# A change to a kernel

A Trainium2 kernel in Tile. Each change is traced through the code before it is run; then its result is given, and at the end why.

## The inputs

From the reference program:

~~~python
D_MODEL = 1024
BATCH = 1
SEQ = 512
DEPTH = 1
CHUNK = 64
EPS = 1e-6
POOL_WINDOWS = (2, 4, 8, 16)
POOL_WIDTH = D_MODEL
POOL_GROUP = POOL_WIDTH // len(POOL_WINDOWS)
LRU_WIDTH = D_MODEL
LRU_BLOCKS = 16
LRU_BLOCK = LRU_WIDTH // LRU_BLOCKS
CONV_WIDTH = 4
LRU_C = 8.0
SB_HEADS = 8
SB_HEAD_DIM = 128
SB_WIDTH = SB_HEADS * SB_HEAD_DIM
Q_BLOCK = 128
N_BRANCH = 3
IN_COLS = POOL_WIDTH + LRU_WIDTH + 3 * SB_WIDTH + N_BRANCH * D_MODEL
D_FF = ((8 * D_MODEL + 3 * 256 - 1) // (3 * 256)) * 256
kernel_name = "hybrid_pool_rglru_stickbreak_block"
_drawn_inputs = setup_inputs
def setup_inputs(seed: int = 0) -> dict:
    key = jax.random.key(seed)
    ks = jax.random.split(key, 24)
    f32 = jnp.float32
    nrm = lambda k, shape, s: jax.random.normal(k, shape, f32) * s
    u = jax.random.uniform(ks[13], (DEPTH, LRU_WIDTH), f32, minval=0.9, maxval=0.999)
    p = u ** (1.0 / LRU_C)
    lru_lambda = jnp.log(p) - jnp.log1p(-p)
    return {
        "x": nrm(ks[0], (BATCH, SEQ, D_MODEL), 1.0),
        "norm_mix": 1.0 + nrm(ks[1], (DEPTH, D_MODEL), 0.02),
        "w_in": nrm(ks[2], (DEPTH, D_MODEL, IN_COLS), D_MODEL ** -0.5),
        "b_gate": nrm(ks[3], (DEPTH, N_BRANCH * D_MODEL), 0.01),
        "w_pool": nrm(ks[4], (DEPTH, len(POOL_WINDOWS), POOL_GROUP, POOL_GROUP), POOL_GROUP ** -0.5),
        "pool_scale": 1.0 + nrm(ks[5], (DEPTH, POOL_WIDTH), 0.1),
        "conv_w": nrm(ks[6], (DEPTH, CONV_WIDTH, LRU_WIDTH), CONV_WIDTH ** -0.5),
        "conv_b": nrm(ks[7], (DEPTH, LRU_WIDTH), 0.01),
        "w_rg": nrm(ks[8], (DEPTH, LRU_BLOCKS, LRU_BLOCK, LRU_BLOCK), LRU_BLOCK ** -0.5),
        "b_rg": nrm(ks[9], (DEPTH, LRU_WIDTH), 0.01),
        "w_ig": nrm(ks[10], (DEPTH, LRU_BLOCKS, LRU_BLOCK, LRU_BLOCK), LRU_BLOCK ** -0.5),
        "b_ig": nrm(ks[11], (DEPTH, LRU_WIDTH), 0.01),
        "lru_lambda": lru_lambda,
        "q_norm": 1.0 + nrm(ks[14], (DEPTH, SB_HEAD_DIM), 0.02),
        "k_norm": 1.0 + nrm(ks[15], (DEPTH, SB_HEAD_DIM), 0.02),
        "w_branch": nrm(ks[16], (DEPTH, N_BRANCH, D_MODEL, D_MODEL), D_MODEL ** -0.5),
        "w_out": nrm(ks[17], (DEPTH, D_MODEL, D_MODEL), D_MODEL ** -0.5),
        "norm_ffn": 1.0 + nrm(ks[18], (DEPTH, D_MODEL), 0.02),
        "w_ffn_gate": nrm(ks[19], (DEPTH, D_MODEL, D_FF), D_MODEL ** -0.5),
        "w_ffn_up": nrm(ks[20], (DEPTH, D_MODEL, D_FF), D_MODEL ** -0.5),
        "w_ffn_down": nrm(ks[21], (DEPTH, D_FF, D_MODEL), D_FF ** -0.5),
    }
def setup_inputs(seed=0):
    import zlib
    import numpy as np
    out = dict(_drawn_inputs(seed))
    spreads = {}
    factors = {'norm_mix': 3.849,
     'b_gate': 8.0,
     'b_rg': 56.405,
     'b_ig': 48.043,
     'q_norm': 8.0,
     'k_norm': 8.0,
     'norm_ffn': 4.571,
     'conv_b': 6.204}
    for name, (base, spread) in spreads.items():
        noise = np.random.default_rng([zlib.crc32(name.encode()), seed]).standard_normal(out[name].shape)
        drawn = base * np.exp(spread * noise) if base else spread * noise
        out[name] = __import__('jax').numpy.asarray(drawn.astype(out[name].dtype))
    for name, factor in factors.items():
        out[name] = (out[name] * factor).astype(out[name].dtype)
    return out
~~~

## The kernel

This version passes the check below.

~~~python
from contextlib import ExitStack
import concourse.bass as bass
import concourse.tile as tile
from concourse import mybir
from concourse.masks import make_identity
from concourse._compat import with_exitstack
F32 = mybir.dt.float32
F32R = mybir.dt.float32r
BF16 = mybir.dt.bfloat16
AF = mybir.ActivationFunctionType
ALU = mybir.AluOpType
AX = mybir.AxisListType
PSUM = bass.MemoryType.PSUM
P = 128
S = 512
D = 1024
KT = D // P
NS = S // P
DFF = 2816
NF = DFF // P
EPS = 1e-6
HD = 128
QSCALE = float(HD) ** -0.5
NEG = -1.0e30
VEC_SIZES = [
    ("norm_mix", 8), ("b_gate", 24), ("pool_scale", 8), ("conv_w", 32), ("conv_b", 8),
    ("b_rg", 8), ("b_ig", 8), ("lru_lambda", 8), ("q_norm", 1), ("k_norm", 1), ("norm_ffn", 8),
]
VOFF = {}
_o = 0
for _n, _s in VEC_SIZES:
    VOFF[_n] = _o
    _o += _s
NV = _o
ZSEG = {3: (0, 512), 0: (512, 128), 2: (640, 384), 1: (1024, 256)}
ZW = 1280
WTSEG = {0: (0, 0, 4), 1: (512, 1, 3), 3: (896, 2, 2), 2: (1152, 2, 2)}
WTW = 1408
@with_exitstack
def layer_kernel(ctx: ExitStack, tc: tile.TileContext, x, xt, vecs, w_in, w_pool, w_rg, w_ig,
                 w_branch, w_out, w_fg, w_fu, w_fd, out):
    nc = tc.nc
    act = nc.scalar.activation
    dve = nc.vector
    cst = ctx.enter_context(tc.tile_pool(name="cst", bufs=1))
    wp = ctx.enter_context(tc.tile_pool(name="wp", bufs=3))
    mp = ctx.enter_context(tc.tile_pool(name="mp", bufs=8))
    specs = []
    def cols(ap, k0, nk, c0, nc_):
        return ap[k0 * P:(k0 + nk) * P, c0:c0 + nc_].rearrange("(k p) c -> p k c", p=P)
    def add_chunk256(key, ap, c0):
        specs.append((key + (0,), cols(ap, 0, 4, c0, 256), 4, 256))
        specs.append((key + (1,), cols(ap, 4, 4, c0, 256), 4, 256))
    def add_qkv(g):
        for t in range(3):
            add_chunk256(("qkv", g, t), w_in, 2048 + t * 1024 + g * 256)
    def add_gate(br, c):
        add_chunk256(("gate", br, c), w_in, 5120 + br * 1024 + c * 256)
    def add_branch(br, c):
        add_chunk256(("br", br, c), w_branch[br], c * 256)
    def add_pool(g):
        add_chunk256(("pool", g), w_in, g * 256)
    def add_lru(c):
        add_chunk256(("lru", c), w_in, 1024 + c * 256)
    add_pool(0)
    add_pool(1)
    add_gate(0, 0)
    add_pool(2)
    add_gate(0, 1)
    add_pool(3)
    add_gate(0, 2)
    add_lru(0)
    add_branch(0, 0)
    add_gate(0, 3)
    for c in range(1, 4):
        add_lru(c)
        add_branch(0, c)
    add_qkv(0)
    for c in range(2):
        add_gate(1, c)
        add_branch(1, c)
    add_qkv(1)
    for c in range(2, 4):
        add_gate(1, c)
        add_branch(1, c)
    add_qkv(2)
    add_gate(2, 0)
    add_qkv(3)
    for c in range(1, 4):
        add_gate(2, c)
    for c in range(4):
        add_branch(2, c)
    for c in range(NF // 2):
        add_chunk256(("fg", c), w_fg, c * 256)
        add_chunk256(("fu", c), w_fu, c * 256)
    for e in range(2):
        for k in range(NF // 2):
            specs.append((("fd", e, k), cols(w_fd, 2 * k, 2, e * 512, 512), 2, 512))
    ready = {}
    state = {"i": 0}
    def load_split(src, shape, name, hl_alloc, dma_only=False):
        raw = wp.tile(shape, F32, tag="raw", name="raw" + name)
        nc.sync.dma_start(raw, src)
        hi, lo = hl_alloc(name)
        def split():
            act(hi, raw, AF.Copy)
            dve.tensor_tensor(lo, raw, hi.bitcast(F32), ALU.subtract)
        if dma_only:
            return hi, lo, split
        split()
        return hi, lo
    def emit_next():
        i = state["i"]
        if i >= len(specs):
            return
        key, src, a, b = specs[i]
        state["i"] = i + 1
        ready[key] = load_split(src, [P, a, b], str(i), lambda n: (
            wp.tile([P, a, b], F32R, tag="whi", name="whi" + n),
            wp.tile([P, a, b], F32R, tag="wlo", name="wlo" + n)))
    def weights(*key):
        while key not in ready:
            emit_next()
        while len(ready) < 3 and state["i"] < len(specs):
            emit_next()
        return ready.pop(key)
    def mm3(ps, lh, ll, rh, rl, start, stop):
        nc.tensor.matmul(ps, lh, rh, start=start, stop=False)
        nc.tensor.matmul(ps, lh, rl, start=False, stop=False)
        nc.tensor.matmul(ps, ll, rh, start=False, stop=stop)
    vt = cst.tile([P, NV], F32, tag="vt", name="vt")
    nc.sync.dma_start(vt, vecs)
    def vcol(name, i=0):
        o = VOFF[name] + i
        return vt[:, o:o + 1]
    idn = cst.tile([P, P], F32, tag="idn", name="idn")
    make_identity(nc, idn)
    ones = cst.tile([P, P], F32, tag="ones", name="ones")
    nc.gpsimd.memset(ones, 1.0)
    def rsqrt(y, ms, n, sfx):
        t = cst.tile([P, n], F32, tag="rsq" + sfx, name="rsq" + sfx)
        act(t, ms, AF.Ln)
        act(t, t, AF.Exp, scale=-0.5)
        dve.tensor_tensor(y, t, t, ALU.mult)
        dve.tensor_tensor(y, y, ms, ALU.mult)
        dve.tensor_scalar(y, y, -0.5, 1.5, ALU.mult, ALU.add)
        dve.tensor_tensor(y, y, t, ALU.mult)
    merged = []
    sp = ctx.enter_context(tc.tile_pool(name="sp", bufs=52))
    pmm = ctx.enter_context(tc.tile_pool(name="pmm", bufs=3, space=PSUM))
    def slot(name, dt=F32):
        return sp.tile([P, S], dt, tag="s", name=name)
    def slot_r(name):
        return slot(name, F32R)
    def split_hl(src, nm):
        h = slot_r(nm + "h")
        l = slot_r(nm + "l")
        act(h, src, AF.Copy)
        dve.tensor_tensor(l, src, h.bitcast(F32), ALU.subtract)
        return h, l
    bg = []
    def tick(n=1):
        for _ in range(n):
            if bg:
                bg.pop(0)()
    def chan_chunk(key, rhs, nticks=0):
        pss = [pmm.tile([P, S], F32, tag="mm", name="ps_" + "_".join(map(str, key)) + f"_{j}")
               for j in range(2)]
        for half in range(2):
            wh, wl = weights(*key, half)
            for j in range(2):
                for kk in range(4):
                    k = 4 * half + kk
                    cs = slice(j * P, (j + 1) * P)
                    mm3(pss[j], wh[:, kk, cs], wl[:, kk, cs], rhs[k][0], rhs[k][1],
                        k == 0, k == KT - 1)
                tick(nticks)
        return pss
    def merge(br, c, pss, gts):
        for j in range(2):
            if br == 0:
                m = mp.tile([P, S], F32, tag="m", name=f"m{c}{j}")
                dve.tensor_tensor(m, pss[j], gts[j], ALU.mult)
                merged.append(m)
            else:
                m = merged[2 * c + j]
                dve.tensor_tensor(gts[j], pss[j], gts[j], ALU.mult)
                dve.tensor_tensor(m, m, gts[j], ALU.add)
    with ExitStack() as mix:
        ap1 = mix.enter_context(tc.tile_pool(name="ap1", bufs=1))
        pz = mix.enter_context(tc.tile_pool(name="pz", bufs=1, space=PSUM))
        paux = mix.enter_context(tc.tile_pool(name="paux", bufs=2, space=PSUM))
        xta = ap1.tile([P, 4, S], F32, tag="qk", name="xta", bufs=1)
        xtb = [ap1.tile([P, 2, S], F32, tag="A", name=f"xtb{i}", bufs=2) for i in range(2)]
        xts = [xta[:, k, :] for k in range(4)] + [xtb[k // 2][:, k % 2, :] for k in range(4)]
        def load_xt(k):
            nc.sync.dma_start(xts[k], xt[k * P:(k + 1) * P, :])
        ht = []
        def make_h(k):
            hh = slot_r(f"hh{k}")
            hl = slot_r(f"hl{k}")
            gcol = vcol("norm_mix", k)
            act(hh, xts[k], AF.Copy, scale=gcol)
            dve.scalar_tensor_tensor(hl, xts[k], gcol, hh.bitcast(F32), ALU.mult, ALU.subtract)
            ht.append((hh, hl))
        emit_next()
        for k in range(4):
            load_xt(k)
            make_h(k)
        emit_next()
        for k in range(4, KT):
            load_xt(k)
            make_h(k)
        emit_next()
        idb = cst.tile([P, P], BF16, tag="idb", name="idb")
        make_identity(nc, idb)
        mask = cst.tile([P, P], BF16, tag="mask", name="mask")
        nc.gpsimd.memset(mask, 0.0)
        nc.gpsimd.affine_select(out=mask, in_=mask, compare_op=ALU.is_gt, fill=NEG, base=0,
                                pattern=[[-1, P]], channel_multiplier=1)
        invpos = cst.tile([P, 16], F32, tag="invpos", name="invpos")
        for i in range(16):
            nc.gpsimd.memset(invpos[:, i:i + 1], 1.0 / (i + 1))
        wth = ap1.tile([P, WTW], F32R, tag="wth", name="wth")
        wtl = ap1.tile([P, WTW], F32R, tag="wtl", name="wtl")
        zpad = slice(WTSEG[3][0], WTSEG[3][0] + P)
        nc.gpsimd.memset(wth[:, zpad].bitcast(F32), 0.0)
        nc.gpsimd.memset(wtl[:, zpad].bitcast(F32), 0.0)
        rx16 = cst.tile([P, 16], F32, tag="rx16", name="rx16")
        rx2 = cst.tile([P, 16], F32, tag="rx2", name="rx2")
        rx = cst.tile([P, NS], F32, tag="rx", name="rx")
        rb = ap1.tile([P, S], F32, tag="rb", name="rb")
        def input_rms():
            ssq = cst.tile([P, NS], F32, tag="ssqa", name="ssqa")
            ms = cst.tile([P, NS], F32, tag="msa", name="msa")
            xa = ap1.tile([P, 2, D], F32, tag="qk", name="xa", bufs=1)
            xb = [ap1.tile([P, D], F32, tag="A", name=f"xb{i}", bufs=2) for i in range(2)]
            for s, t in enumerate([xa[:, 0, :], xa[:, 1, :], xb[0], xb[1]]):
                nc.sync.dma_start(t, x[s * P:(s + 1) * P, :])
                act(t, t, AF.Square, accum_out=ssq[:, s:s + 1])
            dve.tensor_scalar(ms, ssq, 1.0 / D, EPS, ALU.mult, ALU.add)
            rsqrt(rx, ms, NS, "a")
            ps = paux.tile([P, S], F32, tag="aux", name="rbps")
            for s in range(NS):
                dg = slot(f"dg{s}")
                dve.tensor_scalar(dg[:, 0:P], idn, rx[:, s:s + 1], None, ALU.mult)
                nc.tensor.matmul(ps[:, s * P:(s + 1) * P], ones, dg[:, 0:P], start=True, stop=True)
            dve.tensor_copy(rb, ps)
            for t in range(2):
                for j in range(2):
                    dve.tensor_copy(rx16.rearrange("p (t s j) -> p t s j", t=2, j=2)[:, t, :, j], rx)
            dve.tensor_tensor(rx2, rx16, rx16, ALU.mult)
            dve.tensor_scalar(rx2, rx2, 1.0 / HD, None, ALU.mult)
        qg = cst.tile([P, 1], F32, tag="qg", name="qg")
        dve.tensor_scalar(qg, vcol("q_norm"), QSCALE, None, ALU.mult)
        lam = vt[:, VOFF["lru_lambda"]:VOFF["lru_lambda"] + 8]
        lt = [cst.tile([P, 8], F32, tag=f"lt{i}", name=f"lt{i}") for i in range(5)]
        nlam, eb, ex, s2, acc = lt
        dve.tensor_scalar(nlam, lam, -1.0, None, ALU.mult)
        dve.tensor_tensor(ex, nlam, lam, ALU.min)
        nc.gpsimd.memset(eb, 2.718281828459045)
        nc.gpsimd.tensor_tensor(ex, eb, ex, ALU.pow)
        dve.tensor_scalar(s2, ex, 2.0, None, ALU.add)
        dve.reciprocal(s2, s2)
        dve.tensor_tensor(ex, ex, s2, ALU.mult)
        dve.tensor_tensor(s2, ex, ex, ALU.mult)
        dve.tensor_scalar(acc, s2, 1.0 / 17, 1.0 / 15, ALU.mult, ALU.add)
        for n in (13, 11, 9, 7, 5, 3, 1):
            dve.tensor_tensor(acc, acc, s2, ALU.mult)
            dve.tensor_scalar(acc, acc, 1.0 / n, None, ALU.add)
        dve.tensor_tensor(acc, acc, ex, ALU.mult)
        dve.tensor_scalar(nlam, nlam, 0.0, 0.5, ALU.max, ALU.mult)
        dve.tensor_tensor(acc, acc, nlam, ALU.add)
        cpos = cst.tile([P, 8], F32, tag="cpos", name="cpos")
        cneg = cst.tile([P, 8], F32, tag="cneg", name="cneg")
        dve.tensor_scalar(cpos, acc, 8.0, None, ALU.mult)
        dve.tensor_scalar(cneg, acc, -16.0, None, ALU.mult)
        def tok_chunk(key, nticks=0):
            pss = [pmm.tile([P, 2, 256], F32, tag="mm", name="ps_" + "_".join(map(str, key)) + f"_{j}")
                   for j in range(2)]
            for half in range(2):
                wh, wl = weights(*key, half)
                for h in range(2):
                    for s in (2 * h, 2 * h + 1):
                        ts_ = slice(s * P, (s + 1) * P)
                        for kk in range(4):
                            k = 4 * half + kk
                            mm3(pss[h][:, s % 2, :], ht[k][0][:, ts_], ht[k][1][:, ts_],
                                wh[:, kk, :], wl[:, kk, :], k == 0 and s % 2 == 0,
                                k == KT - 1 and s % 2 == 1)
                    tick(nticks)
            return pss
        ypool = []
        pool_p = {}
        pool_w = {}
        def load_pool_weights(h):
            raw = wp.tile([P, 4, 256], F32, tag="raw", name=f"rawp{h}")
            nc.sync.dma_start(raw, w_pool[2 * h:2 * h + 2].rearrange("g (k p) c -> p (g k) c", p=P))
            hi = ap1.tile([P, 4, 256], F32R, tag="lhr", name=f"wph{h}", bufs=1)
            lo = ap1.tile([P, 4, 256], F32R, tag="llr", name=f"wpl{h}", bufs=1)
            act(hi, raw, AF.Copy)
            dve.tensor_tensor(lo, raw, hi.bitcast(F32), ALU.subtract)
            pool_w[h] = (hi, lo)
        def evac_u(ps, name):
            u = slot(name)
            act(u, ps, AF.Copy)
            return u
        def pool_mean(g, j, u):
            w = 2 << g
            dve.tensor_tensor(u, u, rb, ALU.mult)
            prev, sh = u, 1
            while sh < w:
                nxt = slot(f"pw{g}{j}{sh}")
                dve.tensor_copy(nxt[:, 0:sh], prev[:, 0:sh])
                dve.tensor_tensor(nxt[:, sh:], prev[:, sh:], prev[:, 0:S - sh], ALU.add)
                prev = nxt
                sh *= 2
            dve.scalar_tensor_tensor(prev[:, 0:w - 1], prev[:, 0:w - 1], float(w),
                                     invpos[:, 0:w - 1], ALU.mult, ALU.mult)
            dve.scalar_tensor_tensor(u, prev, 1.0 / w, u, ALU.mult, ALU.subtract)
            ph = slot_r(f"ph{g}{j}")
            pl = slot_r(f"pl{g}{j}")
            act(ph, u, AF.Copy)
            dve.tensor_tensor(pl, u, ph.bitcast(F32), ALU.subtract)
            pool_p.setdefault(g, []).append((ph, pl))
        def pool_back(g, j):
            wh, wl = pool_w[g // 2]
            hl = pool_p[g]
            ps = paux.tile([P, S], F32, tag="aux", name=f"pps{g}{j}")
            for kk in range(2):
                k = 2 * (g % 2) + kk
                cs = slice(j * P, (j + 1) * P)
                mm3(ps, wh[:, k, cs], wl[:, k, cs], hl[kk][0], hl[kk][1], kk == 0, kk == 1)
            yh = slot_r(f"yph{g}{j}")
            yl = slot_r(f"ypl{g}{j}")
            sc = vcol("pool_scale", 2 * g + j)
            act(yh, ps, AF.Copy, scale=sc)
            dve.scalar_tensor_tensor(yl, ps, sc, yh.bitcast(F32), ALU.mult, ALU.subtract)
            ypool.append((yh, yl))
        def pool_chunk(g):
            pss = chan_chunk(("pool", g), ht, 1)
            us = [evac_u(pss[j], f"up{g}{j}") for j in range(2)]
            for j in range(2):
                bg.append(lambda j=j, u=us[j]: pool_mean(g, j, u))
            for j in range(2):
                bg.append(lambda j=j: pool_back(g, j))
        def gate_evac(br, c, pss):
            gts = []
            for j in range(2):
                gt = slot(f"gt{br}{c}{j}")
                dve.tensor_tensor(gt, pss[j], rb, ALU.mult)
                act(gt, gt, AF.Sigmoid, bias=vcol("b_gate", 8 * br + 2 * c + j))
                gts.append(gt)
            return gts
        lw = []
        def load_lru_weights():
            for nm, src in (("r", w_rg), ("i", w_ig)):
                raw = wp.tile([P, 8, P], F32, tag="raw", name="rawl" + nm)
                nc.gpsimd.memset(raw, 0.0)
                bd = src.rearrange("(t two) i j -> two i t j", two=2)
                for two in range(2):
                    q = slice(64 * two, 64 * two + 64)
                    nc.sync.dma_start(raw[q, :, q], bd[two])
                hi = ap1.tile([P, 8, P], F32R, tag="lh" + nm, name="lh" + nm)
                lo = ap1.tile([P, 8, P], F32R, tag="ll" + nm, name="ll" + nm)
                act(hi, raw, AF.Copy)
                dve.tensor_tensor(lo, raw, hi.bitcast(F32), ALU.subtract)
                lw.append((hi, lo))
        lru = {}
        def lru_conv(ct, u):
            dve.tensor_tensor(u, u, rb, ALU.mult)
            xc = slot(f"xc{ct}")
            dve.tensor_scalar(xc, u, vcol("conv_w", 24 + ct), vcol("conv_b", ct), ALU.mult, ALU.add)
            for d in range(1, 4):
                dve.scalar_tensor_tensor(xc[:, d:], u[:, 0:S - d], vcol("conv_w", 8 * (3 - d) + ct),
                                         xc[:, d:], ALU.mult, ALU.add)
            xh = slot_r(f"xch{ct}")
            xl = slot_r(f"xcl{ct}")
            act(xh, xc, AF.Copy)
            dve.tensor_tensor(xl, xc, xh.bitcast(F32), ALU.subtract)
            lru[ct] = [xc, xh, xl]
        def lru_gates(ct):
            xc, xh, xl = lru[ct]
            res = []
            for (hi, lo), bn, nm in ((lw[0], "b_rg", "r"), (lw[1], "b_ig", "i")):
                ps = paux.tile([P, S], F32, tag="aux", name=f"lg{nm}{ct}")
                mm3(ps, hi[:, ct, :], lo[:, ct, :], xh, xl, True, True)
                t = slot(f"lt{nm}{ct}")
                act(t, ps, AF.Sigmoid, bias=vcol(bn, ct))
                res.append(t)
            r, ig = res
            dve.tensor_tensor(ig, ig, xc, ALU.mult)
            lru[ct] = [r, ig]
        def lru_tanh(cts):
            for ct in cts:
                t = slot(f"th{ct}")
                act(t, lru[ct][0], AF.Tanh, scale=cpos[:, ct:ct + 1])
                lru[ct].append(t)
        def lru_exp(cts):
            for ct in cts:
                r = lru[ct][0]
                act(r, r, AF.Exp, scale=cneg[:, ct:ct + 1])
        def lru_sqrt(cts):
            for ct in cts:
                s_ = slot(f"sq{ct}")
                act(s_, lru[ct][2], AF.Sqrt)
                lru[ct].append(s_)
        ylru = {}
        def lru_scan(ct):
            e, ix, t, s_ = lru.pop(ct)
            dve.scalar_tensor_tensor(t, e, 1.0, t, ALU.add, ALU.mult)
            dve.tensor_scalar(t, t, -1.0, 1.0, ALU.mult, ALU.add)
            dve.scalar_tensor_tensor(s_, t, 1.0, s_, ALU.add, ALU.mult)
            dve.tensor_tensor(s_, s_, ix, ALU.mult)
            h = slot(f"h{ct}")
            dve.tensor_tensor_scan(h, t, s_, 0.0, ALU.mult, ALU.add)
            ylru[ct] = h
        def lru_chunk(c):
            pss = chan_chunk(("lru", c), ht, 1)
            for j in range(2):
                u = evac_u(pss[j], f"lu{c}{j}")
                bg.append(lambda ct=2 * c + j, u=u: lru_conv(ct, u))
            for j in range(2):
                bg.append(lambda ct=2 * c + j: lru_gates(ct))
            cts = (2 * c, 2 * c + 1)
            for f in (lru_tanh, lru_exp, lru_sqrt):
                bg.append(lambda f=f: f(cts))
            for ct in cts:
                bg.append(lambda ct=ct: lru_scan(ct))
        g0 = {}
        def gate0(c):
            g0[c] = gate_evac(0, c, chan_chunk(("gate", 0, c), ht, 1))
        def branch0(c):
            merge(0, c, chan_chunk(("br", 0, c), ypool, 1), g0.pop(c))
        pool_chunk(0)
        load_pool_weights(0)
        input_rms()
        pool_chunk(1)
        gate0(0)
        bg.append(lambda: load_pool_weights(1))
        pool_chunk(2)
        gate0(1)
        pool_chunk(3)
        bg.append(load_lru_weights)
        gate0(2)
        lru_chunk(0)
        branch0(0)
        gate0(3)
        for c in range(1, 4):
            lru_chunk(c)
            branch0(c)
        ysb = {}
        ysb_hl = {}
        def qkv_group(g, nticks):
            qk = ap1.tile([P, 2, NS, 256], F32, tag="qk", name=f"qk{g}", bufs=1)
            ssq = ap1.tile([P, 16], F32, tag="assq", name=f"assq{g}", bufs=2)
            rs = ap1.tile([P, 16], F32, tag="ars", name=f"ars{g}", bufs=2)
            for t in range(2):
                pss = tok_chunk(("qkv", g, t), nticks)
                for h in range(2):
                    act(qk[:, t, 2 * h:2 * h + 2, :], pss[h], AF.Copy)
                    sq = slot(f"sq{g}{t}{h}")
                    act(sq, pss[h].rearrange("p a b -> p (a b)"), AF.Square)
                    dve.tensor_reduce(ssq[:, 8 * t + 4 * h:8 * t + 4 * h + 4],
                                      sq.rearrange("p (a b) -> p a b", b=HD), AX.X, ALU.add)
            dve.tensor_tensor(ssq, ssq, rx2, ALU.mult)
            dve.tensor_scalar(ssq, ssq, EPS, None, ALU.add)
            rsqrt(rs, ssq, 16, f"q{g}")
            dve.tensor_tensor(rs, rs, rx16, ALU.mult)
            pss = tok_chunk(("qkv", g, 2), nticks)
            v = []
            for h in range(2):
                vh = slot_r(f"v{g}{h}h")
                vl = slot_r(f"v{g}{h}l")
                for i in range(2):
                    rc = rx[:, 2 * h + i:2 * h + i + 1]
                    c = slice(256 * i, 256 * i + 256)
                    act(vh[:, c], pss[h][:, i, :], AF.Copy, scale=rc)
                    dve.scalar_tensor_tensor(vl[:, c], pss[h][:, i, :], rc, vh[:, c].bitcast(F32),
                                             ALU.mult, ALU.subtract)
                v.append((vh, vl))
            return qk, v, rs
        def head_tasks(g, j, qk, v, rs):
            h = 2 * g + j
            st = {}
            def scale():
                for t in range(2):
                    blk = qk[:, t, :, j * HD:(j + 1) * HD]
                    r = rs.rearrange("p (t s j) -> p t s j", t=2, j=2)[:, t, :, j:j + 1]
                    dve.tensor_tensor(blk, blk, r.to_broadcast([P, NS, HD]), ALU.mult)
            def trans():
                for t, gcol in ((0, qg), (1, vcol("k_norm"))):
                    pt = paux.tile([P, S], F32, tag="aux", name=f"pq{h}{t}")
                    for s in range(NS):
                        nc.tensor.transpose(pt[:, s * P:(s + 1) * P],
                                            qk[:, t, s, j * HD:(j + 1) * HD], idn)
                    a = slot_r(f"qkh{h}{t}")
                    b = slot_r(f"qkl{h}{t}")
                    act(a, pt, AF.Copy, scale=gcol)
                    dve.scalar_tensor_tensor(b, pt, gcol, a.bitcast(F32), ALU.mult, ALU.subtract)
                    st[t] = (a, b)
            def scores():
                z = pz.tile([P, 1536], F32, tag="z", name=f"z{h}")
                qh, ql = st[0]
                kh, kl = st[1]
                for i in (3, 0, 2, 1):
                    c0, n = ZSEG[i]
                    ii = slice(i * P, (i + 1) * P)
                    w = max(n, 256)
                    mm3(z[:, c0:c0 + w], qh[:, ii], ql[:, ii], kh[:, 0:w], kl[:, 0:w], True, False)
                    nc.tensor.matmul(z[:, c0 + n - P:c0 + n], idb, mask, start=False, stop=True)
                A = ap1.tile([P, ZW], F32, tag="A", name=f"A{h}", bufs=2)
                zz = z[:, 0:ZW]
                act(A, zz, AF.Abs)
                act(A, A, AF.Exp, scale=-1.0)
                act(A, A, AF.Ln, bias=1.0)
                dve.scalar_tensor_tensor(A, zz, 0.0, A, ALU.max, ALU.add)
                for c0, n in ZSEG.values():
                    seg = A[:, c0:c0 + n][:, ::-1]
                    dve.tensor_tensor_scan(seg, ones[:, 0:1].to_broadcast([P, n]), seg, 0.0,
                                           ALU.mult, ALU.add)
                dve.tensor_tensor(A, zz, A, ALU.subtract)
                st["A"] = A
            def expw():
                A = st["A"]
                act(A, A, AF.Exp)
            def wtrans():
                A = st["A"]
                for c0, blocks in ((0, [(i, 0) for i in range(4)]),
                                   (512, [(i, 1) for i in range(1, 4)]),
                                   (1024, [(3, 3), (2, 2), (3, 2)])):
                    pt = paux.tile([P, S], F32, tag="aux", name=f"pw{h}_{c0}")
                    for n, (i, k) in enumerate(blocks):
                        zc = ZSEG[i][0] + k * P
                        nc.tensor.transpose(pt[:, n * P:(n + 1) * P], A[:, zc:zc + P], idn)
                    n = len(blocks) * P
                    act(wth[:, c0:c0 + n], pt[:, 0:n], AF.Copy)
                    dve.tensor_tensor(wtl[:, c0:c0 + n], pt[:, 0:n], wth[:, c0:c0 + n].bitcast(F32),
                                      ALU.subtract)
            def yout():
                ps = paux.tile([P, S], F32, tag="aux", name=f"py{h}")
                for n, k in enumerate((0, 1, 2, 3)):
                    c0, q0, nq = WTSEG[k]
                    vh, vl = v[k // 2]
                    vs = slice((k % 2) * 256 + j * HD, (k % 2) * 256 + (j + 1) * HD)
                    ws = slice(c0, c0 + nq * P)
                    mm3(ps[:, q0 * P:], vh[:, vs], vl[:, vs], wth[:, ws], wtl[:, ws], n == 0, n == 3)
                if g < 2:
                    y = slot(f"ysb{h}")
                    dve.tensor_copy(y, ps)
                    ysb[h] = y
                else:
                    ysb_hl[h] = split_hl(ps, f"ys{h}")
            return scale, trans, scores, expw, wtrans, yout
        def queue_attention(g, *qkv):
            a, b = head_tasks(g, 0, *qkv), head_tasks(g, 1, *qkv)
            nop = lambda: None
            bg.extend([a[0], a[1], b[0], a[2], b[1], nop, nop, a[3], nop, a[4], b[2], a[5],
                       nop, nop, b[3], nop, b[4], nop, b[5]])
        def gate_branch(br, cs):
            for c in cs:
                gts = gate_evac(br, c, chan_chunk(("gate", br, c), ht, 1))
                merge(br, c, chan_chunk(("br", br, c), ylru_hl, 1), gts)
        queue_attention(0, *qkv_group(0, 1))
        ylru_hl = [split_hl(ylru.pop(ct), f"yl{ct}") for ct in range(KT)]
        gate_branch(1, (0, 1))
        queue_attention(1, *qkv_group(1, 1))
        gate_branch(1, (2, 3))
        queue_attention(2, *qkv_group(2, 1))
        def gate2(c, n=1):
            return gate_evac(2, c, chan_chunk(("gate", 2, c), ht, n))
        g2 = [gate2(0)]
        queue_attention(3, *qkv_group(3, 1))
        for h in range(4):
            bg.append(lambda h=h: ysb_hl.update({h: split_hl(ysb.pop(h), f"ys{h}")}))
        g2 += [gate2(1), gate2(2, 2), gate2(3, 3)]
        tick(len(bg))
    mt = []
    wo = {}
    def load_out(e):
        for kp in range(4):
            raw = wp.tile([P, 2, 512], F32, tag="raw", name=f"rawo{e}{kp}")
            nc.sync.dma_start(raw, cols(w_out, 2 * kp, 2, e * 512, 512))
            for i in range(2):
                wo[e, 2 * kp + i] = split_hl(raw[:, i, :], f"wo{e}{kp}{i}")
    for c in range(4):
        merge(2, c, chan_chunk(("br", 2, c), ysb_hl), g2[c])
        for j in range(2):
            mt.append(split_hl(merged[2 * c + j], f"mt{c}{j}"))
        if c == 1:
            load_out(0)
    load_out(1)
    with ExitStack() as ffn:
        hp = ffn.enter_context(tc.tile_pool(name="hp", bufs=16))
        tp = ffn.enter_context(tc.tile_pool(name="tp", bufs=6))
        pp = ffn.enter_context(tc.tile_pool(name="pp", bufs=5, space=PSUM))
        def scratch(name):
            return tp.tile([P, S], F32, tag="t", name=name)
        def h2_tile(name):
            return hp.tile([P, S], F32R, tag="h", name=name)
        x1 = [[None, None] for _ in range(NS)]
        ssq2 = cst.tile([P, NS, 2], F32, tag="ssqb", name="ssqb")
        ms2 = cst.tile([P, NS], F32, tag="msb", name="msb")
        rs2 = cst.tile([P, NS], F32, tag="rsb", name="rsb")
        h2 = [(h2_tile(f"h2h{k}"), h2_tile(f"h2l{k}")) for k in range(KT)]
        x1n = {}
        def out_proj(s):
            ts_ = slice(s * P, (s + 1) * P)
            for e in range(2):
                xr = scratch(f"xr{s}{e}")
                nc.sync.dma_start(xr, x[ts_, e * 512:(e + 1) * 512])
                ps = pmm.tile([P, S], F32, tag="mm", name=f"po{s}{e}")
                for k in range(KT):
                    wh, wl = wo[e, k]
                    mm3(ps, mt[k][0][:, ts_], mt[k][1][:, ts_], wh, wl, k == 0, k == KT - 1)
                t = mp.tile([P, S], F32, tag="m", name=f"x1{s}{e}")
                dve.tensor_tensor(t, ps, xr, ALU.add)
                x1[s][e] = t
                xn = scratch(f"xn{s}{e}")
                act(xn, t, AF.Square, accum_out=ssq2[:, s, e:e + 1])
                x1n[s, e] = xn
            c = slice(s, s + 1)
            dve.tensor_tensor(ms2[:, c], ssq2[:, s, 0:1], ssq2[:, s, 1:2], ALU.add)
            dve.tensor_scalar(ms2[:, c], ms2[:, c], 1.0 / D, EPS, ALU.mult, ALU.add)
            rsqrt(rs2[:, c], ms2[:, c], 1, f"b{s}")
            for e in range(2):
                dve.tensor_scalar(x1n[s, e], x1[s][e], rs2[:, c], None, ALU.mult)
        def h2_half(hf):
            hs = slice(256 * hf, 256 * hf + 256)
            for kp in range(KT // 2):
                pt = pp.tile([P, 2, 256], F32, tag="mm", name=f"pt2_{hf}{kp}")
                for i in range(2):
                    k = 2 * kp + i
                    for s in (2 * hf, 2 * hf + 1):
                        nc.tensor.transpose(pt[:, i, (s % 2) * P:(s % 2 + 1) * P],
                                            x1n[s, k // 4][:, (k % 4) * P:(k % 4 + 1) * P], idn)
                for i in range(2):
                    k = 2 * kp + i
                    gcol = vcol("norm_ffn", k)
                    hh, hl = h2[k]
                    act(hh[:, hs], pt[:, i, :], AF.Copy, scale=gcol)
                    dve.scalar_tensor_tensor(hl[:, hs], pt[:, i, :], gcol, hh[:, hs].bitcast(F32),
                                             ALU.mult, ALU.subtract)
        for s in range(NS):
            out_proj(s)
            if s == 2:
                h2_half(0)
        def tok_proj(key, e, nk, lhs, finish):
            pss = [(pmm if e == 1 and s < 3 else pp).tile([P, S], F32, tag="mm", name=f"po_{key}{e}{s}")
                   for s in range(NS)]
            for kc in range(nk // 2):
                wh, wl = weights(key, e, kc)
                for s in range(NS):
                    ts_ = slice(s * P, (s + 1) * P)
                    for kk in range(2):
                        k = 2 * kc + kk
                        mm3(pss[s], lhs[k][0][:, ts_], lhs[k][1][:, ts_], wh[:, kk, :], wl[:, kk, :],
                            k == 0, k == nk - 1)
            for s in range(NS):
                finish(e, s, pss[s])
        acts = []
        for c in range(NF // 2):
            pss = {}
            for nm in ("fg", "fu"):
                pss[nm] = [(pmm if nm == "fg" else pp).tile([P, S], F32, tag="mm", name=f"p{nm}{c}{j}")
                           for j in range(2)]
                split = c == 0 and nm == "fg"
                ww = {}
                for hf in range(2 if split else 1):
                    hs = slice(256 * hf, 256 * hf + 256) if split else slice(0, S)
                    for half in range(2):
                        if hf == 0:
                            ww[half] = weights(nm, c, half)
                        wh, wl = ww[half]
                        for j in range(2):
                            cs = slice(j * P, (j + 1) * P)
                            for kk in range(4):
                                k = 4 * half + kk
                                mm3(pss[nm][j][:, hs], wh[:, kk, cs], wl[:, kk, cs],
                                    h2[k][0][:, hs], h2[k][1][:, hs], k == 0, k == KT - 1)
                    if split and hf == 0:
                        h2_half(1)
            for j in range(2):
                sg = scratch(f"sg{c}{j}")
                act(sg, pss["fg"][j], AF.Silu)
                dve.tensor_tensor(sg, sg, pss["fu"][j], ALU.mult)
                h = slot_r(f"ah{c}{j}")
                l = slot_r(f"al{c}{j}")
                act(h, sg, AF.Copy)
                dve.tensor_tensor(l, sg, h.bitcast(F32), ALU.subtract)
                acts.append((h, l))
        def finish_out(e, s, ps):
            o = scratch(f"o{e}{s}")
            dve.tensor_tensor(o, ps, x1[s][e], ALU.add)
            nc.sync.dma_start(out[s * P:(s + 1) * P, e * 512:(e + 1) * 512], o)
        for e in range(2):
            tok_proj("fd", e, NF, acts, finish_out)
_INS = ["x", "xt", "vecs", "w_in", "w_pool", "w_rg", "w_ig", "w_branch", "w_out",
        "w_ffn_gate", "w_ffn_up", "w_ffn_down"]
def kernel(**inputs):
    import numpy as _np
    import concourse.bacc as _bacc
    import concourse.tile as _tile
    from concourse import mybir as _mybir
    from concourse.bass_utils import run_bass_kernel_spmd as _run
    nc = _bacc.Bacc("TRN2", target_bir_lowering=False, num_devices=1)
    lay = {n: inputs[n][0] for n in _INS if n not in ("xt", "vecs")}
    lay["xt"] = inputs["x"][0].T
    lay["vecs"] = _np.concatenate([inputs[n].reshape(-1, P) for n, _ in VEC_SIZES]).T
    arrays, args = {}, []
    for name in _INS:
        a = _np.ascontiguousarray(lay[name])
        arrays[f"in_{name}_dram"] = a
        args.append(nc.dram_tensor(f"in_{name}_dram", a.shape, _mybir.dt.from_np(a.dtype),
                                   kind="ExternalInput").ap())
    o = nc.dram_tensor("out_0_dram", (1, S, D), F32, kind="ExternalOutput").ap()
    with _tile.TileContext(nc) as tc:
        layer_kernel(tc, *args, o[0])
    r = _run(nc, [arrays], core_ids=[0])
    return r.results[0]["out_0_dram"]
~~~

## The check

Each version is built for the chip and then run in the instruction-level simulator with its race detector on. The run must end, and the outputs must be finite and agree with the reference within bounds. A version can fail by a data race, a semaphore race, a deadlock, NaN or inf, wrong values, a read of memory that it has not written, or a refusal by the build. The simulator fills memory that was never written with NaN and refuses most reads of bytes that still belong to an earlier tile. Tile gives a tile its slot at its first write; tiles of one tag take their slots in the order in which the code first writes them, while other ready work may be reordered; a deadlock over slots is found when the kernel is built. The race detector takes semaphore waits and drains, with what follows from them, as order. Queue order serves between TensorE's matmuls and transposes, except in the row-tile case below; on another engine it does not order a compute instruction's write after an earlier compute instruction's read, whatever the distance. It also counts as data races, when nothing orders them, two engines on one PSUM bank and 32-partition quadrant, reads included; two matmuls from different row tiles of one tiling mode into one bank and quadrant; and two Pool instructions in which different Q7 cores both read or both write the same 16 partitions, the cores being counted from each operand's start partition. A wait on an engine's compute instruction covers its earlier compute instructions. Most reads of SBUF or PSUM bytes last written under another tensor's name are refused, padding included.

## Change 1, to the kernel above

~~~diff
--- before.py
+++ after.py
@@ -32,10 +32,10 @@
     VOFF[_n] = _o
     _o += _s
 NV = _o
-ZSEG = {3: (0, 512), 0: (512, 128), 2: (640, 384), 1: (1024, 256)}
-ZW = 1280
-WTSEG = {0: (0, 0, 4), 1: (512, 1, 3), 3: (896, 2, 2), 2: (1152, 2, 2)}
-WTW = 1408
+ZSEG = {3: (0, 0, 512), 0: (1, 0, 128), 2: (1, 128, 384), 1: (1, 512, 256)}
+ZW = (512, 768)
+WTSEG = {0: (0, 0, 0), 1: (1, 0, 1), 3: (2, 0, 2), 2: (2, 256, 2)}
+WTW = (512, 384, 512)
 @with_exitstack
 def layer_kernel(ctx: ExitStack, tc: tile.TileContext, x, xt, vecs, w_in, w_pool, w_rg, w_ig,
                  w_branch, w_out, w_fg, w_fu, w_fd, out):
@@ -115,6 +115,16 @@
             return
         key, src, a, b = specs[i]
         state["i"] = i + 1
+        if i == 0:
+            hi = wp.tile([P, a, b], F32R, tag="whi", name="whi0")
+            lo = wp.tile([P, a, b], F32R, tag="wlo", name="wlo0")
+            raw = wp.tile([P, a, b], F32, tag="raw", name="raw0")
+            state["first"] = lambda c: (
+                nc.sync.dma_start(raw[:, c, :], src[:, c, :]),
+                act(hi[:, c, :], raw[:, c, :], AF.Copy),
+                dve.tensor_tensor(lo[:, c, :], raw[:, c, :], hi[:, c, :].bitcast(F32), ALU.subtract))
+            ready[key] = hi, lo
+            return
         ready[key] = load_split(src, [P, a, b], str(i), lambda n: (
             wp.tile([P, a, b], F32R, tag="whi", name="whi" + n),
             wp.tile([P, a, b], F32R, tag="wlo", name="wlo" + n)))
@@ -137,8 +147,13 @@
     make_identity(nc, idn)
     ones = cst.tile([P, P], F32, tag="ones", name="ones")
     nc.gpsimd.memset(ones, 1.0)
+    def use_log_exp():
+        if state.get("act") != "log_exp":
+            tc.keep_in_program_order(nc.scalar.preload_act_table_set("natural_log_exp_and_others"))
+            state["act"] = "log_exp"
     def rsqrt(y, ms, n, sfx):
         t = cst.tile([P, n], F32, tag="rsq" + sfx, name="rsq" + sfx)
+        use_log_exp()
         act(t, ms, AF.Ln)
         act(t, t, AF.Exp, scale=-0.5)
         dve.tensor_tensor(y, t, t, ALU.mult)
@@ -190,9 +205,12 @@
         ap1 = mix.enter_context(tc.tile_pool(name="ap1", bufs=1))
         pz = mix.enter_context(tc.tile_pool(name="pz", bufs=1, space=PSUM))
         paux = mix.enter_context(tc.tile_pool(name="paux", bufs=2, space=PSUM))
-        xta = ap1.tile([P, 4, S], F32, tag="qk", name="xta", bufs=1)
-        xtb = [ap1.tile([P, 2, S], F32, tag="A", name=f"xtb{i}", bufs=2) for i in range(2)]
-        xts = [xta[:, k, :] for k in range(4)] + [xtb[k // 2][:, k % 2, :] for k in range(4)]
+        def staging(nm):
+            a = ap1.tile([P, 4, S], F32, tag="qk", name=nm, bufs=1)
+            return [a[:, k, :] for k in range(4)] + [
+                ap1.tile([P, S], F32, tag=t, name=f"{nm}{t}{i}", bufs=2)
+                for t in ("A0", "A1") for i in range(2)]
+        xts = staging("xt")
         def load_xt(k):
             nc.sync.dma_start(xts[k], xt[k * P:(k + 1) * P, :])
         ht = []
@@ -205,6 +223,8 @@
             ht.append((hh, hl))
         emit_next()
         for k in range(4):
+            if k % 2 == 0:
+                state["first"](slice(k, k + 2))
             load_xt(k)
             make_h(k)
         emit_next()
@@ -221,25 +241,26 @@
         invpos = cst.tile([P, 16], F32, tag="invpos", name="invpos")
         for i in range(16):
             nc.gpsimd.memset(invpos[:, i:i + 1], 1.0 / (i + 1))
-        wth = ap1.tile([P, WTW], F32R, tag="wth", name="wth")
-        wtl = ap1.tile([P, WTW], F32R, tag="wtl", name="wtl")
-        zpad = slice(WTSEG[3][0], WTSEG[3][0] + P)
-        nc.gpsimd.memset(wth[:, zpad].bitcast(F32), 0.0)
-        nc.gpsimd.memset(wtl[:, zpad].bitcast(F32), 0.0)
+        wth = [ap1.tile([P, w], F32R, tag=f"wth{i}", name=f"wth{i}") for i, w in enumerate(WTW)]
+        wtl = [ap1.tile([P, w], F32R, tag=f"wtl{i}", name=f"wtl{i}") for i, w in enumerate(WTW)]
+        nc.gpsimd.memset(wth[2][:, 0:P].bitcast(F32), 0.0)
+        nc.gpsimd.memset(wtl[2][:, 0:P].bitcast(F32), 0.0)
         rx16 = cst.tile([P, 16], F32, tag="rx16", name="rx16")
         rx2 = cst.tile([P, 16], F32, tag="rx2", name="rx2")
         rx = cst.tile([P, NS], F32, tag="rx", name="rx")
         rb = ap1.tile([P, S], F32, tag="rb", name="rb")
         def input_rms():
-            ssq = cst.tile([P, NS], F32, tag="ssqa", name="ssqa")
+            ssq = cst.tile([P, NS, 2], F32, tag="ssqa", name="ssqa")
             ms = cst.tile([P, NS], F32, tag="msa", name="msa")
-            xa = ap1.tile([P, 2, D], F32, tag="qk", name="xa", bufs=1)
-            xb = [ap1.tile([P, D], F32, tag="A", name=f"xb{i}", bufs=2) for i in range(2)]
-            for s, t in enumerate([xa[:, 0, :], xa[:, 1, :], xb[0], xb[1]]):
-                nc.sync.dma_start(t, x[s * P:(s + 1) * P, :])
-                act(t, t, AF.Square, accum_out=ssq[:, s:s + 1])
-            dve.tensor_scalar(ms, ssq, 1.0 / D, EPS, ALU.mult, ALU.add)
+            for n, t in enumerate(staging("xs")):
+                sj, ej = divmod(n, 2)
+                nc.sync.dma_start(t, x[sj * P:(sj + 1) * P, ej * 512:(ej + 1) * 512])
+                act(t, t, AF.Square, accum_out=ssq[:, sj, ej:ej + 1])
+            dve.tensor_tensor(ms, ssq[:, :, 0], ssq[:, :, 1], ALU.add)
+            dve.tensor_scalar(ms, ms, 1.0 / D, EPS, ALU.mult, ALU.add)
             rsqrt(rx, ms, NS, "a")
+            bg.extend([lambda: None, rms_broadcast])
+        def rms_broadcast():
             ps = paux.tile([P, S], F32, tag="aux", name="rbps")
             for s in range(NS):
                 dg = slot(f"dg{s}")
@@ -349,6 +370,7 @@
             for j in range(2):
                 gt = slot(f"gt{br}{c}{j}")
                 dve.tensor_tensor(gt, pss[j], rb, ALU.mult)
+                state["act"] = "sigmoid"
                 act(gt, gt, AF.Sigmoid, bias=vcol("b_gate", 8 * br + 2 * c + j))
                 gts.append(gt)
             return gts
@@ -392,6 +414,7 @@
             dve.tensor_tensor(ig, ig, xc, ALU.mult)
             lru[ct] = [r, ig]
         def lru_tanh(cts):
+            state["act"] = "lru"
             for ct in cts:
                 t = slot(f"th{ct}")
                 act(t, lru[ct][0], AF.Tanh, scale=cpos[:, ct:ct + 1])
@@ -451,7 +474,8 @@
             branch0(c)
         ysb = {}
         ysb_hl = {}
-        def qkv_group(g, nticks):
+        def qkv_group(g):
+            nticks = 1
             qk = ap1.tile([P, 2, NS, 256], F32, tag="qk", name=f"qk{g}", bufs=1)
             ssq = ap1.tile([P, 16], F32, tag="assq", name=f"assq{g}", bufs=2)
             rs = ap1.tile([P, 16], F32, tag="ars", name=f"ars{g}", bufs=2)
@@ -467,19 +491,20 @@
             dve.tensor_scalar(ssq, ssq, EPS, None, ALU.add)
             rsqrt(rs, ssq, 16, f"q{g}")
             dve.tensor_tensor(rs, rs, rx16, ALU.mult)
+            v = []
+            queue_attention(g, qk, v, rs)
             pss = tok_chunk(("qkv", g, 2), nticks)
-            v = []
             for h in range(2):
                 vh = slot_r(f"v{g}{h}h")
                 vl = slot_r(f"v{g}{h}l")
                 for i in range(2):
-                    rc = rx[:, 2 * h + i:2 * h + i + 1]
+                    act(vh[:, 256 * i:256 * i + 256], pss[h][:, i, :], AF.Copy,
+                        scale=rx[:, 2 * h + i:2 * h + i + 1])
+                for i in range(2):
                     c = slice(256 * i, 256 * i + 256)
-                    act(vh[:, c], pss[h][:, i, :], AF.Copy, scale=rc)
-                    dve.scalar_tensor_tensor(vl[:, c], pss[h][:, i, :], rc, vh[:, c].bitcast(F32),
-                                             ALU.mult, ALU.subtract)
+                    dve.scalar_tensor_tensor(vl[:, c], pss[h][:, i, :], rx[:, 2 * h + i:2 * h + i + 1],
+                                             vh[:, c].bitcast(F32), ALU.mult, ALU.subtract)
                 v.append((vh, vl))
-            return qk, v, rs
         def head_tasks(g, j, qk, v, rs):
             h = 2 * g + j
             st = {}
@@ -499,81 +524,85 @@
                     act(a, pt, AF.Copy, scale=gcol)
                     dve.scalar_tensor_tensor(b, pt, gcol, a.bitcast(F32), ALU.mult, ALU.subtract)
                     st[t] = (a, b)
-            def scores():
-                z = pz.tile([P, 1536], F32, tag="z", name=f"z{h}")
+            def scores(a):
+                z = pz.tile([P, 512 * (a + 1)], F32, tag=f"z{a}", name=f"z{h}_{a}")
                 qh, ql = st[0]
                 kh, kl = st[1]
-                for i in (3, 0, 2, 1):
-                    c0, n = ZSEG[i]
+                for i in ((3,), (0, 2, 1))[a]:
+                    _, c0, n = ZSEG[i]
                     ii = slice(i * P, (i + 1) * P)
                     w = max(n, 256)
                     mm3(z[:, c0:c0 + w], qh[:, ii], ql[:, ii], kh[:, 0:w], kl[:, 0:w], True, False)
                     nc.tensor.matmul(z[:, c0 + n - P:c0 + n], idb, mask, start=False, stop=True)
-                A = ap1.tile([P, ZW], F32, tag="A", name=f"A{h}", bufs=2)
-                zz = z[:, 0:ZW]
+                A = ap1.tile([P, ZW[a]], F32, tag=f"A{a}", name=f"A{h}_{a}", bufs=2)
+                zz = z[:, 0:ZW[a]]
                 act(A, zz, AF.Abs)
+                use_log_exp()
                 act(A, A, AF.Exp, scale=-1.0)
                 act(A, A, AF.Ln, bias=1.0)
                 dve.scalar_tensor_tensor(A, zz, 0.0, A, ALU.max, ALU.add)
-                for c0, n in ZSEG.values():
-                    seg = A[:, c0:c0 + n][:, ::-1]
-                    dve.tensor_tensor_scan(seg, ones[:, 0:1].to_broadcast([P, n]), seg, 0.0,
-                                           ALU.mult, ALU.add)
+                for t, c0, n in ZSEG.values():
+                    if t == a:
+                        seg = A[:, c0:c0 + n][:, ::-1]
+                        dve.tensor_tensor_scan(seg, ones[:, 0:1].to_broadcast([P, n]), seg, 0.0,
+                                               ALU.mult, ALU.add)
                 dve.tensor_tensor(A, zz, A, ALU.subtract)
-                st["A"] = A
+                st["A", a] = A
             def expw():
-                A = st["A"]
-                act(A, A, AF.Exp)
+                for a in range(2):
+                    A = st["A", a]
+                    act(A, A, AF.Exp)
             def wtrans():
-                A = st["A"]
-                for c0, blocks in ((0, [(i, 0) for i in range(4)]),
-                                   (512, [(i, 1) for i in range(1, 4)]),
-                                   (1024, [(3, 3), (2, 2), (3, 2)])):
-                    pt = paux.tile([P, S], F32, tag="aux", name=f"pw{h}_{c0}")
-                    for n, (i, k) in enumerate(blocks):
-                        zc = ZSEG[i][0] + k * P
-                        nc.tensor.transpose(pt[:, n * P:(n + 1) * P], A[:, zc:zc + P], idn)
-                    n = len(blocks) * P
-                    act(wth[:, c0:c0 + n], pt[:, 0:n], AF.Copy)
-                    dve.tensor_tensor(wtl[:, c0:c0 + n], pt[:, 0:n], wth[:, c0:c0 + n].bitcast(F32),
-                                      ALU.subtract)
+                for n, (c0, blocks) in enumerate(((0, [(i, 0) for i in range(4)]),
+                                                  (0, [(i, 1) for i in range(1, 4)]),
+                                                  (P, [(3, 3), (2, 2), (3, 2)]))):
+                    pt = paux.tile([P, S], F32, tag="aux", name=f"pw{h}_{n}")
+                    for m, (i, k) in enumerate(blocks):
+                        a, zc, _ = ZSEG[i]
+                        zc += k * P
+                        nc.tensor.transpose(pt[:, m * P:(m + 1) * P], st["A", a][:, zc:zc + P], idn)
+                    w = len(blocks) * P
+                    act(wth[n][:, c0:c0 + w], pt[:, 0:w], AF.Copy)
+                    dve.tensor_tensor(wtl[n][:, c0:c0 + w], pt[:, 0:w],
+                                      wth[n][:, c0:c0 + w].bitcast(F32), ALU.subtract)
             def yout():
                 ps = paux.tile([P, S], F32, tag="aux", name=f"py{h}")
                 for n, k in enumerate((0, 1, 2, 3)):
-                    c0, q0, nq = WTSEG[k]
+                    t, c0, q0 = WTSEG[k]
                     vh, vl = v[k // 2]
                     vs = slice((k % 2) * 256 + j * HD, (k % 2) * 256 + (j + 1) * HD)
-                    ws = slice(c0, c0 + nq * P)
-                    mm3(ps[:, q0 * P:], vh[:, vs], vl[:, vs], wth[:, ws], wtl[:, ws], n == 0, n == 3)
+                    ws = slice(c0, c0 + (4 - q0) * P)
+                    mm3(ps[:, q0 * P:], vh[:, vs], vl[:, vs], wth[t][:, ws], wtl[t][:, ws],
+                        n == 0, n == 3)
                 if g < 2:
                     y = slot(f"ysb{h}")
                     dve.tensor_copy(y, ps)
                     ysb[h] = y
                 else:
                     ysb_hl[h] = split_hl(ps, f"ys{h}")
-            return scale, trans, scores, expw, wtrans, yout
+            return scale, trans, lambda: scores(0), lambda: scores(1), expw, wtrans, yout
         def queue_attention(g, *qkv):
             a, b = head_tasks(g, 0, *qkv), head_tasks(g, 1, *qkv)
             nop = lambda: None
-            bg.extend([a[0], a[1], b[0], a[2], b[1], nop, nop, a[3], nop, a[4], b[2], a[5],
-                       nop, nop, b[3], nop, b[4], nop, b[5]])
+            bg.extend([a[0], a[1], b[0], a[2], a[3], b[1], nop, a[4], b[2], a[5], b[3], a[6],
+                       nop, b[4], nop, b[5], nop, b[6]])
         def gate_branch(br, cs):
             for c in cs:
                 gts = gate_evac(br, c, chan_chunk(("gate", br, c), ht, 1))
                 merge(br, c, chan_chunk(("br", br, c), ylru_hl, 1), gts)
-        queue_attention(0, *qkv_group(0, 1))
+        qkv_group(0)
         ylru_hl = [split_hl(ylru.pop(ct), f"yl{ct}") for ct in range(KT)]
         gate_branch(1, (0, 1))
-        queue_attention(1, *qkv_group(1, 1))
+        qkv_group(1)
         gate_branch(1, (2, 3))
-        queue_attention(2, *qkv_group(2, 1))
+        qkv_group(2)
         def gate2(c, n=1):
             return gate_evac(2, c, chan_chunk(("gate", 2, c), ht, n))
         g2 = [gate2(0)]
-        queue_attention(3, *qkv_group(3, 1))
+        qkv_group(3)
         for h in range(4):
             bg.append(lambda h=h: ysb_hl.update({h: split_hl(ysb.pop(h), f"ys{h}")}))
-        g2 += [gate2(1), gate2(2, 2), gate2(3, 3)]
+        g2 += [gate2(1), gate2(2), gate2(3, 2)]
         tick(len(bg))
     mt = []
     wo = {}
~~~

### Trace

1. Hunks in order.
   - `ZSEG`, `ZW`, `WTSEG`, `WTW` become split by tile: indices only.
   - `emit_next` loads chunk 0 in two pieces through `state["first"]`: tags raw, whi, wlo.
   - `use_log_exp` adds an activation table preload on ScalarE.
   - `staging` replaces xta/xtb and xa/xb: tags qk, A0, A1.
   - `wth`/`wtl` become three tiles each, with two memsets.
   - `input_rms` uses `ssq` [128,4,2], then queues `[lambda: None, rms_broadcast]` on `bg`. The writes of `rb`, `rx16` and `rx2` move into `rms_broadcast`.
   - `state["act"]` markers are added in `gate_evac` and `lru_tanh`.
   - `qkv_group` calls `queue_attention` before the v chunk, and the v evacuation is regrouped.
   - `scores` splits into two PSUM tiles z0 and z1, with A0 and A1 in SBUF. `expw`, `wtrans` and `yout` follow, and the task list and tick counts change.

2. Chunk 0. `emit_next()` with i=0 makes the tiles, stores the lambda and fills `ready[key]`. In the k loop, k=0 writes columns 0:2 and k=2 writes 2:4 of raw, hi and lo. All four k planes are written before `pool_chunk(0)` reads them. The lambda evaluates DMA, then Copy, then subtract, in that order. Closed.

3. Space. A: before, 2 x 1280 x 4 = 10240 bytes. After, 2 x 512 x 4 + 2 x 768 x 4 = 10240 bytes. wth: 512+384+512 = 1408, as before. `ssqa` grows from 16 to 32 bytes. PSUM: z0 one bank, z1 two, paux two, pmm three, eight in all. Closed by the sum.

4. Staging. Each call writes qk (4 x 512) and four [128,512] tiles, A0 twice and A1 twice with bufs=2. The A1 slot is sized to 768. For x, n=0..7 gives sj=0..3 and ej=0,1: n=0 is row block 0 columns 0:512, n=5 is block 2 columns 512:1024, n=7 is block 3 columns 512:1024. The eight `accum_out` columns are all written before `ms` reads them. Closed.

5. Scores. Tile a=0: i=3 writes 0:512, one bank. Tile a=1: i=0 writes 0:256 (w=256) and mask 0:128. i=2 then starts at 128 and writes 128:512. Its `start=True` clears the bank's bits and overwrites 128:512, after group 0 has ended. This agrees with the Trainium skill's PSUM page, where the clear touches bits and not data. i=1 writes 512:768 in the second bank. `zz` reads 0:768, all written. Closed.

6. wtrans. n=2 writes wth[2] 128:512 from (3,3),(2,2),(3,2), and the memset wrote 0:128. `yout` k=3 reads wth[2] 0:256 (zero, then (3,3)) into output columns 256:512. k=2 reads 256:512. k=1 reads 384 columns into 128:512. The widths match q0. Closed.

7. Does `yout` run before `v` is filled? The list `v` is passed by reference. `tok_chunk` ticks 2 halves x 2 h = 4 times after the queue is extended, so with an empty queue it pops a[0], a[1], b[0], a[2]. a[6] sits at index 11. Closed by the count.

8. Deferred broadcast: is `rb` written before its first reader? The main sequence is unchanged:
   `pool_chunk(0)`, `load_pool_weights(0)`, `input_rms()`, `pool_chunk(1)`.
   In `pool_chunk(0)`, `chan_chunk` ticks an empty `bg`. Then `bg.append(lambda j=j, u=us[j]: pool_mean(g, j, u))` runs twice and `pool_back` is appended twice. `bg` holds 4 entries: mean00, mean01, back00, back01.
   `input_rms()` runs next and does `bg.extend([lambda: None, rms_broadcast])`, which appends at the tail. `bg` is now mean00, mean01, back00, back01, nop, rms_broadcast.
   `pool_chunk(1)` calls `chan_chunk(..., 1)`, whose tick stands inside `for j`, so 2 halves x 2 j = 4 ticks. `bg.pop(0)` takes mean00 first.

9. mean00 begins with `dve.tensor_tensor(u, u, rb, ALU.mult)`. The only writer of `rb` is `dve.tensor_copy(rb, ps)` inside `rms_broadcast`, at index 5 of the queue. The 4 ticks of `pool_chunk(1)` emit both means and both backs. `rms_broadcast` is emitted only at the second tick of `gate0(0)`. Before the change, `input_rms` wrote `rb` directly, ahead of those ticks.

10. Could another line write `rb` or reorder this? `rb = ap1.tile([P, S], F32, tag="rb", name="rb")` only names it, and no memset touches it. The scheduler follows dependencies taken from program order. With the read traced first, the later write has to come after that read and cannot feed it. No schedule supplies the 512 columns. The tile has no earlier write, so it also has no slot at that read. mean01 does the same.

11. Remaining places. `gate_evac` of `gate0(0)` follows four ticks (nop, rms_broadcast, mean10, mean11), so its own `rb` is written. Queue length before `qkv_group(0)`: 6, then 6 after pool 1, 3 after gate 0 and its load, 4 after pool 2, 0, 5 with pool 3 and the lru load, 1, 9 after lru 0, 5, 1, 9, 5, 10, 6, 11, 7. The eight q/k ticks drain 7, so `ylru` is complete at its pop. Group 0 then has 18 tasks against 4+16 ticks, so qk1 finds its slot's readers already emitted. For group 3, 18-4-4 = 10 tasks remain before the q chunk and 6 after it. b[1] at index 5 has been emitted, so qk3 is clear too.

12. Table preload: `rsqrt` and `scores` call it before Exp and Ln, and both functions are in the named set by the Trainium skill's ScalarE page. `expw` may follow a Sigmoid. By the same page, a pass of the compiler back end puts a load before every activation that needs one. No fault is established.

13. Weighing: the splits and the reordered attention tasks close by count. The read of `rb` by the first two `pool_mean` tasks precedes its only write on every schedule. The forecast is a refused read of never-written memory. The same fault might surface as NaN, or as a builder complaint about an unallocated tile, but the unwritten read comes first.

Verdict before the run: it reads memory that it has not written, or goes out of bounds (chance of passing: 3 in 100).

### Result

The version read memory that it had not written, or went out of bounds.

~~~text
RuntimeError: Attempt to read data for sbuf tensor rb_192 (id: 51) accessed memory that's uninitialized
~~~

## Trying a fix

Steps 8 to 10 found this fault: `rb_192` (id 51) in the message is the tile `rb`, read uninitialized by the first `pool_mean`, queued ahead of `rms_broadcast`. A repair must trace the broadcast before both queued means; placing its pair at the queue's head keeps the deferral.

~~~diff
--- before.py
+++ after.py
@@ -260,5 +260,5 @@
             dve.tensor_scalar(ms, ms, 1.0 / D, EPS, ALU.mult, ALU.add)
             rsqrt(rx, ms, NS, "a")
-            bg.extend([lambda: None, rms_broadcast])
+            bg[:0] = [lambda: None, rms_broadcast]
         def rms_broadcast():
             ps = paux.tile([P, S], F32, tag="aux", name="rbps")
~~~

The four ticks of `pool_chunk(1)` now emit the empty task, `rms_broadcast` and both means of group 0, so `rb` is written first. Both backs follow in `gate0(0)`, still before `load_pool_weights(1)` replaces their weights. Queue lengths stay 6, 6, 3, so later counts hold. The four `dg` slots fit beside the 16 of `ht`. What remains is a fault hidden behind the first, in the attention split or the table preload; none shows in the counts. Chance of passing: 90 in 100.

The patched version passed the check.

The run confirms the order: with the pair at the queue's head, `rb` is written before both means of group 0 read it, and no hidden fault showed in the attention split or the preload. The patched version was not run on a chip. The patch cures the fault and keeps the deferral by one task. The message names no instruction, so the first `pool_mean` as its reader is likely, not shown.

## Why change 1 failed

The rule comes from the checker: most reads of SBUF that was never written are refused, as the message shows for `rb`. Dependencies follow the order in which the tasks are traced, so a write traced later cannot feed an earlier read. In the kernel before the change, `input_rms` wrote `rb` itself, ahead of the ticks.

A chip would be harmed too, as the code settles: both means would multiply by whatever bytes the slot held.

The trace in hindsight. The forecast was right. Steps 8 and 9 decided it, with the queue positions and the tick count, and both recount correctly. So do the queue lengths of step 11, the 10240 bytes of step 3 and the segment widths of steps 5 and 6.

Step 13's open doubt, NaN or a builder complaint instead, is settled: the read was refused. Step 12's preload and the attention splits of steps 5 to 7 and 11 stand unchanged in the patched version, so the check accepts them together, in the simulator only.

To carry over. When a tile's write moves into a deferred task queue, list the entries already queued and count the ticks, then confirm that the writer is popped before every read of the tile is traced, in a queued task or in the main sequence.
